# A change to a kernel

A Trainium2 kernel in Tile. Each change is traced through the code before it is run; then its result is given, and at the end why.

## The inputs

From the reference program:

~~~python
D_MODEL = 1024
BATCH = 1
SEQ = 1024
DEPTH = 1
N_M = 4
HD_M = 128
MW = N_M * HD_M
MLSTM_CHUNK = 128
CONV_W = 5
N_A = 4
HD_A = 64
AW = N_A * 2 * HD_A
D_MIX = MW + AW
Q_BLOCK = 128
REL_BUCKETS = 32
REL_MAX_DIST = 128
D_FF = 4 * D_MODEL
EPS = 1e-6
C_QK_M = 0
C_V_M = 2 * MW
C_O_M = 3 * MW
C_G = 4 * MW
C_Q_A = C_G + 4 * N_M
C_K_A = C_Q_A + AW
C_V_A = C_K_A + AW
D_IN = C_V_A + AW
kernel_name = 'hybrid_mlstm_diffattn_block'
_drawn_inputs = setup_inputs
def setup_inputs(seed: int = 0) -> dict:
    key = jax.random.key(seed)
    ks = jax.random.split(key, 20)
    f32 = jnp.float32
    nrm = lambda k, s, sc: jax.random.normal(k, s, f32) * sc
    forget_base = jnp.array([0.0, 1.0, 0.0, 1.0], f32)[:, None] * jnp.linspace(3.0, 6.0, N_M, dtype=f32)[None, :]
    return {
        'x': nrm(ks[0], (BATCH, SEQ, D_MODEL), 1.0),
        'norm1_g': 1.0 + nrm(ks[1], (DEPTH, D_MODEL), 0.02),
        'w_in': nrm(ks[2], (DEPTH, D_MODEL, D_IN), D_MODEL ** -0.5),
        'conv_w': nrm(ks[3], (DEPTH, CONV_W, 2 * MW), CONV_W ** -0.5),
        'conv_b': nrm(ks[4], (DEPTH, 2 * MW), 0.01),
        'gate_b': forget_base[None] + nrm(ks[5], (DEPTH, 4, N_M), 0.1),
        'mlstm_norm_g': 1.0 + nrm(ks[6], (DEPTH, MW), 0.02),
        'q_norm_g': 1.0 + nrm(ks[7], (DEPTH, HD_A), 0.02),
        'k_norm_g': 1.0 + nrm(ks[8], (DEPTH, HD_A), 0.02),
        'lambdas': nrm(ks[9], (DEPTH, 4, HD_A), 0.1),
        'diff_norm_g': 1.0 + nrm(ks[10], (DEPTH, AW), 0.02),
        'rel_bias': nrm(ks[11], (REL_BUCKETS, N_A), 0.5),
        'w_out': nrm(ks[12], (DEPTH, D_MIX, D_MODEL), D_MIX ** -0.5),
        'norm2_g': 1.0 + nrm(ks[13], (DEPTH, D_MODEL), 0.02),
        'w_ff1': nrm(ks[14], (DEPTH, D_MODEL, D_FF), D_MODEL ** -0.5),
        'w_ff2': nrm(ks[15], (DEPTH, D_FF, D_MODEL), D_FF ** -0.5),
    }
def setup_inputs(seed=0):
    import zlib
    import numpy as np
    out = dict(_drawn_inputs(seed))
    spreads = {}
    factors = {'conv_b': 8.0,
     'mlstm_norm_g': 7.942,
     'q_norm_g': 5.437,
     'k_norm_g': 5.831,
     'lambdas': 5.165,
     'diff_norm_g': 5.466,
     'norm2_g': 3.322}
    for name, (base, spread) in spreads.items():
        noise = np.random.default_rng([zlib.crc32(name.encode()), seed]).standard_normal(out[name].shape)
        drawn = base * np.exp(spread * noise) if base else spread * noise
        out[name] = __import__('jax').numpy.asarray(drawn.astype(out[name].dtype))
    for name, factor in factors.items():
        out[name] = (out[name] * factor).astype(out[name].dtype)
    return out
~~~

## The kernel

This version passes the check below. Parts that the changes do not touch are left out, as marked.

~~~python
import heapq
import math
from contextlib import ExitStack, nullcontext
import concourse.bass as bass
import concourse.tile as tile
from concourse import mybir
from concourse._compat import with_exitstack
from concourse.masks import make_identity
F32 = mybir.dt.float32
F32R = mybir.dt.float32r
AF = mybir.ActivationFunctionType
ALU = mybir.AluOpType
# ... lines 13 to 16 left out
KT = D // P
NC = S // P
NH = 4
HB = 512
# ... lines 21 to 40 left out
class Plan:
    def __init__(self):
        self.jobs = []
    def job(self, how, reads, writes, due=None, behind=()):
        self.jobs.append([how, reads, writes, due, behind])
    def run(self):
        jobs, n = self.jobs, len(self.jobs)
        before = [set() for _ in jobs]
        after = [set() for _ in jobs]
# ... lines 50 to 76 left out
        latest, at, t = [None] * n, {}, 4.9
# ... lines 78 to 96 left out
        while left:
            best = []
            for i in left:
                if any(k not in end for k in before[i]):
                    continue
                for e, (c, f) in jobs[i][0].items():
                    ready = max([end[k][0] + (0.0 if end[k][1] == e else lag[end[k][1]]) for k in before[i]] + [0.0])
                    best.append((max(ready, free[e]), latest[i], i, e, c, f))
# ... lines 105 to 117 left out
            out.append((start, len(out), f))
# ... lines 119 to 121 left out
def hybrid_block_kernel(ctx: ExitStack, tc: tile.TileContext, xT, xR, w_v, w_k, w_c, w_va, w_qg, w_o, w_1, w_2, w_2q, vec, rel, outT):
# ... lines 123 to 152 left out
    def add_to(dst, src):
        nc.gpsimd.dma_start(dst, src, accum_op=ALU.add, max_dma_last_dim=4096)
# ... lines 155 to 215 left out
    wraw = w2ctx.enter_context(tc.tile_pool(reuse_waits="tile", name="wraw", bufs=1))
    for i in range(2):
        wraw.tile([P, 1056], F32, tag="raw", name=f"raw_first{i}", bufs=2)
    wraw.tile([P, 56], F32, name="between")
    wpools, wsize = [], (2176, 2176, 2176, 2048, 2176)
    for name, slots, ctx2 in (("wpool2", (0, 1), w2ctx), ("wpool3", (2, 3, 4), wctx)):
        wpools.append(ctx2.enter_context(tc.tile_pool(reuse_waits="tile", name=name, bufs=1)))
# ... lines 223 to 228 left out
    def w_tiles(name, n=1024):
        i = wturn[0] % (5 if len(wpools) == 2 else 2)
        wturn[0] += 1
        raw = wraw.tile([P, 1056], F32, tag="raw", name=f"raw_{name}", bufs=2)
        return *w_both(i, name, n), raw
    def wstage(name, lo_eng, n=1024):
        hi, lo, raw = w_tiles(name, n)
        def load(src, at, n):
            sl = slice(at, at + n)
            nc.sync.dma_start(raw[:, sl], src[:, sl])
            with issued():
                nc.scalar.activation(hi[:, sl], raw[:, sl], AF.Copy)
            lo_eng.tensor_tensor(lo[:, sl], raw[:, sl], hi[:, sl].bitcast(F32), op=ALU.subtract)
# ... lines 242 to 249 left out
    kgp = kgctx.enter_context(tc.tile_pool(reuse_waits="tile", name="kgp", bufs=1, side="right"))
# ... lines 251 to 255 left out
    with tc.tile_pool(reuse_waits="tile", name="ps0", bufs=1, space=PSUM) as ps0:
# ... lines 257 to 261 left out
        sub, add, mult = ALU.subtract, ALU.add, ALU.mult
        plan = Plan()
        job = plan.job
        def half(tag, name):
# ... lines 266 to 272 left out
        x12, x21 = ([half(f"{g}{j}", f"xt{g}{j}") for j in range(4)] for g in ("xc", "xb"))
# ... lines 274 to 277 left out
        stp.tile([P, 32], F32, name="above")
        hs = gp.tile([P, 4, HB], F32, tag="z1", name="hs")
        hs = [hs[:, j] for j in range(4)]
        kt = [wraw.tile([P, 1056], F32, tag="raw", name=f"raw_k{i}", bufs=2) for i in range(2)]
# ... lines 282 to 295 left out
        def add_in(reads, writes, dst, x, kb=512, behind=()):
            job({"POOL": (kb, lambda: nc.gpsimd.dma_start(dst(), x(), accum_op=add))}, reads + writes, writes, None, behind)
# ... lines 298 to 325 left out
        def split(dst, x, at, name, g=None, both=True):
# ... lines 327 to 342 left out
        W = {}
# ... lines 344 to 353 left out
        def wsplit2(name, slots, j, x, at, first=False):
# ... lines 355 to 362 left out
        def product(to, a, an, name, slots, start, stop, first=False):
# ... lines 364 to 449 left out
        def keep(t):
            if t == 0:
                u2.append(kgp.tile([P, 4, HB], F32, tag="z1", name="u2"))
# ... lines 453 to 475 left out
        def keep3(t):
            vr[4 + t] = half(f"xb{t}", f"vr{4 + t}")
# ... lines 478 to 507 left out
        def load_x21(j):
            x21b[j] = half(f"xc{j}", f"xtx{j}")
# ... lines 510 to 524 left out
        def query_load(i):
            raw = wraw.tile([P, 1056], F32, tag="raw", name=f"raw_qa{i}", bufs=2)
            raw = raw.rearrange("p (i n) -> p i n", i=2)
            nc.sync.dma_start(raw, w_qg[i].rearrange("p (i n) -> p i n", i=2))
            wqg[i] = [None, None, raw]
        for i, slot in enumerate((0, 1, 2, 4)):
# ... lines 531 to 612 left out
    clock, table, made = [0.0], [], []
    def when(t, f, *args):
        heapq.heappush(table, (t + moved.get(len(made), 0.0), len(made), f, args))
        made.append(t)
    def tick():
        clock[0] += 1
        while table and table[0][0] < clock[0]:
            _, _, f, args = heapq.heappop(table)
            f(*args)
    def proj(src, name):
        earlier.append(copied[0])
        whi, wlo = wsplit(src, name)
        p = psA.tile([P, S], F32, tag="pj", name=f"pj_{name}")
        for half in range(2):
            sl = slice(half * HB, (half + 1) * HB)
# ... lines 628 to 633 left out
    def head_norm(pool, src, z, t, name):
# ... lines 635 to 645 left out
        ends.append(lambda: nc.vector.tensor_tensor(z8, z8, ss[:, :, None].to_broadcast([P, 8, 64]), op=ALU.mult))
# ... lines 647 to 694 left out
    def key_norm(t):
# ... lines 696 to 708 left out
        ends.append(end)
# ... lines 710 to 746 left out
        for (rows, _), at in zip(dirs, (P - 1, 0)):
# ... lines 748 to 788 left out
        for (rows, _), at in zip(dirs, (P - 1, 0)):
# ... lines 790 to 807 left out
    kgp2 = zz2ctx.enter_context(tc.tile_pool(reuse_waits="tile", name="kgp2", bufs=1, side="right"))
# ... lines 809 to 811 left out
    zs.append(kgp2.tile([P, 4, HB], F32, name="z2"))
    z1 = gp.tile([P, 4, HB], F32, tag="z1", name="z1")
    pqa = {}
    for t in range(NC):
# ... lines 816 to 837 left out
        if t == 0:
            pending.append(head_turn(kgp2, "zz", 4, zs[0], 0, False))
        if t in (2, 3, 4, 5):
            distance_bias(t - 2, out.ins)
        if t == 4:
            pending.append(head_turn(kgp2, "zz", 4, zs[1], 1, False))
            pending.append(head_turn(kgp2, "zz", 4, zs[2], 0, True))
# ... lines 845 to 872 left out
    W, PJ = {}, {4: pj0}
    need = []
    for x in fill:
        if x < 8:
            need.append((begin_at[x], x))
# ... lines 878 to 883 left out
    def w_hi(x):
        hi, _, raw = W[x]
        act(hi[:, 0:1024], raw[:, 0:1024], AF.Copy)
    def w_lo(x):
        hi, lo, raw = W[x]
        nc.gpsimd.tensor_tensor(lo[:, 0:1024], raw[:, 0:1024], hi[:, 0:1024].bitcast(F32), op=ALU.subtract)
# ... lines 890 to 899 left out
    def g_room(h):
        raw = wraw.tile([P, 1056], F32, tag="raw", name=f"raw_o{h}", bufs=2)
        hi, lo = w_both(h, f"o{h}")
        gate_w[h][0] = hi, lo, raw
        nc.sync.dma_start(raw[:, 0:1024], w_c[8 + h])
    def g_hi(h):
        hi, _, raw = gate_w[h][0]
        act(hi[:, 0:1024], raw[:, 0:1024], AF.Copy)
    def g_lo(h):
        hi, lo, raw = gate_w[h][0]
        nc.vector.tensor_tensor(lo[:, 0:1024], raw[:, 0:1024], hi[:, 0:1024].bitcast(F32), op=ALU.subtract)
# ... lines 911 to 1083 left out
    for n, t in enumerate((0.3, 0.3, 0.3, 3.9, 3.9, 6.3, 6.3, 9.4)):
        heapq.heappush(table, (t, 10**6 + n, next, (gate_steps, None)))
# ... lines 1086 to 1109 left out
        for j, k, some in turn:
# ... lines 1111 to 1125 left out
    def columns(x):
        PJ[x] = p = psA.tile([P, S], F32, tag="pj", name=f"pj_c{x}")
        for half in range(2):
            sl = slice(half * HB, (half + 1) * HB)
# ... lines 1130 to 1140 left out
    while table:
# ... lines 1142 to 1158 left out
    for tag, bufs in (("pl", 2), ("pav", 1), ("pw", 1)):
# ... lines 1160 to 1163 left out
    for half in range(2):
        for h in range(NH):
            head = Item()
            for qi in range(4):
                it = Item()
                it.h, it.half, it.qi, it.qb, it.head = h, half, qi, 4 * half + qi, head
                items.append(it)
    def att_load(it):
        h, half, hd = it.h, it.half, it.head
        hd.q = tpool.tile([P, 2, HB], F32R, tag="q", name=f"q{half}{h}", bufs=2)
        nc.gpsimd.dma_start(hd.q, q_dram[h][half])
        hd.kk = tpool.tile([P, 2, S], F32R, tag="kk", name=f"kk{half}{h}", bufs=2)
        for g in range(2):
            nc.gpsimd.dma_start(hd.kk[:, :, g * HB : (g + 1) * HB], k_dram[h][g])
        hd.toe = tpool.tile([P, NTOE], F32, tag="toe", name=f"toe{half}{h}", bufs=2)
        first = h * 2048 + 128 * (4 - 4 * half)
        nc.sync.dma_start(hd.toe, bass.AP(tensor=bt_dram.tensor, offset=bt_dram.offset + first, ap=[[1, P], [1, NTOE]]))
    def att_load_v(it):
        h, half, hd = it.h, it.half, it.head
        hd.v = tpool.tile([P, NC, P], F32, tag="v", name=f"v{half}{h}", bufs=2)
# ... lines 1184 to 1220 left out
        it.ats[j2] = at = tpool.tile([P, HB], F32, tag="at", name=f"at{it.qb}{it.h}{j2}", bufs=4)
# ... lines 1222 to 1230 left out
        it.on = tpool.tile([P, P], F32, tag="on", name=f"on{it.qb}{it.h}", bufs=6)
# ... lines 1232 to 1238 left out
    def att_turn(items, V):
        h, half = items[0].h, items[0].half
        po = psB.tile([P, HB], F32, tag="pw" if (half, h) == (0, 2) else "pav", name=f"pt{half}{h}")
# ... lines 1242 to 1244 left out
    def att_hi(it, V):
        V["mv"] = mv = mix[it.half][NH + it.h].rearrange("p i (b t) -> p i b t", t=P)
# ... lines 1247 to 1252 left out
    def load_mix(half):
        for h in range(NH):
            mix[half][h] = opool.tile([P, 2, HB], F32R, tag=f"mix{h}", name=f"mix{half}{h}")
            nc.gpsimd.dma_start(mix[half][h], mx_dram[h][half])
    r2, acc = {}, {}
    def row_norms(half):
        pc = psF.tile([P, HB], F32, tag="q2", name=f"pr2{half}")
        for t in range(4):
            nc.tensor.matmul(pc[:, t : t + 1], acc[half][:, t * P : (t + 1) * P], ones[:, 0:1], start=True, stop=True)
        rc = mpool2.tile([P, 4], F32, tag="rc", name=f"rc2{half}")
# ... lines 1263 to 1265 left out
        p = psF.tile([P, HB], F32, tag="q3", name=f"pb2{half}")
        for t in range(4):
            nc.tensor.matmul(p[:, t * P : (t + 1) * P], rc[:, t : t + 1].to_broadcast([P, P]), ident, start=True, stop=True)
        r2[half] = mpool2.tile([P, HB], F32, tag=("v", "w")[half], name=f"r2{half}")
        nc.vector.tensor_copy(r2[half], p)
# ... lines 1271 to 1281 left out
    def split_ahead(tiles, src, lo_eng, t, pre, floor=-99.0):
        T = {}
# ... lines 1284 to 1288 left out
        def lo():
            h, l, raw = T[0]
            lo_eng.tensor_tensor(l[:, 0:1024], raw[:, 0:1024], h[:, 0:1024].bitcast(F32), op=ALU.subtract)
# ... lines 1292 to 1296 left out
    def gate_pieces():
        w_at = [A["PF"] + 4 * h * A["PS"] for h in range(NH)]
        for h in range(NH):
            T = gate_w[h] if h < 2 else split_ahead(lambda h=h: w_tiles(f"o{h}"), w_c[8 + h], nc.gpsimd, w_at[h], "P")
# ... lines 1301 to 1333 left out
    def swap():
# ... lines 1335 to 1338 left out
        ypool = ctx.enter_context(tc.tile_pool(reuse_waits="tile", name="ypool", bufs=1))
# ... lines 1340 to 1342 left out
        opool = cctx.enter_context(tc.tile_pool(reuse_waits="tile", name="opool", bufs=1))
# ... lines 1344 to 1346 left out
    def w_out(n, half=0):
        raw = opool.tile([P, 1024], F32, tag="raw", name=f"raw_wo{half}{n}", bufs=2)
        hi = opool.tile([P, 1024], F32R, tag="woh", name=f"hi_wo{half}{n}", bufs=3)
        return hi, opool.tile([P, 1024], F32R, tag="wol", name=f"lo_wo{half}{n}", bufs=3), raw
    def first_half():
        sl = slice(0, HB)
        for n in range(KT):
            t = A["OF"] + 2 * n * A["OS"]
            T = split_ahead(lambda n=n: w_out(n), w_o[n], nc.gpsimd, t, "O")
# ... lines 1356 to 1402 left out
    def push(x):
        heapq.heappush(table, x)
    def at_times(slots, transfers):
        for (f, *args), t in zip(transfers, slots):
            push((t, 10**6 + 200 + len(table), f, args))
# ... lines 1408 to 1415 left out
    when(A["SW"], swap)
    first_half()
    for n, it in enumerate(items):
        item_pieces(n, it)
    def h_part(V, n, first, end):
        if first == 0:
            V[0] = psum1(n)
        k_order = (4, 5, 6, 0, 1, 2, 3, 7)
        hi, lo, _ = V["w"][0]
        for j in range(first, end):
            k = k_order[j]
            kt = slice(k * P, (k + 1) * P)
            mm3(V[0], hi[:, kt], lo[:, kt], mix[1][k][:, 0], mix[1][k][:, 1], j == 0, j == KT - 1)
    def h_room(n):
        nc.sync.dma_start(y[1][n], xT[n][:, HB:])
    def h_add(V, n):
        nc.vector.tensor_tensor(y[1][n], V[0], y[1][n], op=ALU.add)
    def h_square(V, n):
        if n == 0:
            acc[1] = opool.tile([P, HB], F32, tag="yacc1", name="yacc1")
        V["sq"] = acc[1] if n == 0 else opool.tile([P, HB], F32, tag="ysq", name=f"ysq1{n}", bufs=1)
        nc.scalar.activation(V["sq"], y[1][n], AF.Square)
        nc.scalar.dma_start(y_dram[1][n], y[1][n])
    def h_sum(V, n):
        if n > 0:
            nc.vector.tensor_tensor(acc[1], acc[1], V["sq"], op=ALU.add)
    def psum1(n):
        if n < 2:
            return psB.tile([P, HB], F32, tag=("pw", "pa")[n], name=f"pw1{n}", bufs=n + 1)
        return psF.tile([P, HB], F32, tag=f"q{4 + n % 4}", name=f"pw1{n}")
    when(A["LM"], load_mix, 1)
    u = A["HS"]
    parts_at = {0: ((0, 0, 7), (3.5, 7, 8)), 1: ((1.75, 0, 4), (2.75, 4, 7), (3.75, 7, 8))}
    ends = {0: 3.75, 1: 4.0}
    for n in range(2, KT):
        parts_at[n] = ((2 * n, 0, 4), (2 * n + 1, 4, 8))
        ends[n] = 2 * n + 2.0
    def room_at(n):
        return A["HF"] + u * ends[n - 3] + 0.01 if n > 2 else -99.0
    for n in range(KT):
        t = A["HF"] + u * parts_at[n][0][0]
        V = {"w": split_ahead(lambda n=n: w_out(n, 1), w_o[n], nc.vector, t, "H", room_at(n))}
        for p, first, end in parts_at[n]:
            when(A["HF"] + u * p, h_part, V, n, first, end)
        t = A["HF"] + u * ends[n]
        when(max(t + A["HX"], A["S2"] + 0.02), h_room, n)
        when(t + A["HE"], h_add, V, n)
        if 1 <= n < 7:
            f, *args = coarse_sums("a6")[n - 1]
            push((t + A["HE"] + 0.005, 10**6 + 200 + len(table), add_with, (n, f, *args)))
        when(t + A["HQ"], h_square, V, n)
        when(t + A["HA"], h_sum, V, n)
    def run(until):
        while table and table[0][0] < until:
            _, _, f, args = heapq.heappop(table)
            f(*args)
    run(A["S2"])
    tpool.tile([P, 88], F32, name="above")
    bctx.close()
    mctx2, fctx = ExitStack(), ExitStack()
    mpool2 = mctx2.enter_context(tc.tile_pool(reuse_waits="tile", name="mpool2", bufs=1, side="right"))
    y1pool = mctx2.enter_context(tc.tile_pool(reuse_waits="tile", name="y1pool", bufs=1, side="right"))
    xctx = ExitStack()
    xpool = xctx.enter_context(tc.tile_pool(reuse_waits="tile", name="xpool", bufs=1, side="right"))
    yq.append([y1pool.tile([P, 2, HB], F32, tag=f"y1_{j}", name=f"y1_{j}") for j in range(KT // 2)])
    y.append([yq[1][n // 2][:, n % 2] for n in range(KT)])
    def parts(pool, name, shape, tag=None, bufs=1):
        return [pool.tile(shape, F32R, tag=f"{tag or name}{x}", name=f"{name}{x}", bufs=bufs) for x in "hl"]
    def cut_hi(dst, src, idx=slice(None)):
        nc.scalar.activation(dst[0][idx], src, AF.Copy)
    def cut_lo(dst, src, idx=slice(None)):
        nc.vector.tensor_tensor(dst[1][idx], src, dst[0][idx].bitcast(F32), op=ALU.subtract)
    def cut(*args):
        cut_hi(*args)
        cut_lo(*args)
    xf = {i: parts(xpool, f"x{i}", [P, 4, HB]) for i in (1, 2)}
    wa = [parts(mpool2, f"wa{i}", [P, 2, HB]) for i in range(2)]
    wb, we = (parts(mpool2, n, [P, 2, HB]) for n in ("wb", "we"))
    wd = [parts(mpool2, f"wd{i}", [P, HB]) for i in range(2)]
    raw_e, raw_o = {}, {}
# ... lines 1496 to 1501 stand in the diff
        else:
            raw_o[c] = ypool.tile([P, 2, HB], F32, tag="y0_0", name=f"ro{c}")
        nc.sync.dma_start(raw_o[c].rearrange("p a b -> p (a b)"), w_1[2 * c + 1])
    def w_a(c):
        return (*wa, wb, we)[c] if c < 4 else wa[c % 2]
    def normed(l, j):
        for n in (2 * j, 2 * j + 1):
            nc.vector.scalar_tensor_tensor(y[l][n], y[l][n], g2[:, n : n + 1], r2[l], op0=ALU.mult, op1=ALU.mult)
    def block(k, l):
        return [yq[l][2 * k], yq[l][2 * k + 1]]
    def x_part(i, src, j):
        return xf[i], src[j], (slice(None), slice(2 * j, 2 * j + 2))
    psctx.close()
    psF = ctx.enter_context(tc.tile_pool(reuse_waits="tile", name="psF", bufs=1, space=PSUM))
    norms = row_norms(0)
    when(A["N0"], next, norms)
    when(A["N1"], next, norms, None)
    for j in range(4):
        t = A["XN"] + j * A["XD"]
        when(t, normed, 0, j)
        when(t + A["XH"], lambda a: cut_hi(*a), x_part(1 + j // 2, block(j // 2, 0), j % 2))
        when(t + A["XL"], lambda a: cut_lo(*a), x_part(1 + j // 2, block(j // 2, 0), j % 2))
        t = A["WN"] + j * A["WD"]
        when(A["RE"] if j < 2 else t - 2 * A["WD"] + A["WL"] + 0.01, load_e, j)
        when(t, lambda c: cut_hi(w_a(c), raw_e[c]), j)
        when(t + A["WL"], lambda c: cut_lo(w_a(c), raw_e[c]), j)
    run(1e9)
    order.close()
    cctx.close()
    x2pool = fctx.enter_context(tc.tile_pool(reuse_waits="tile", name="x2pool", bufs=1))
    xf |= {i: parts(x2pool, f"x{i}", [P, 4, HB]) for i in (3, 6, 5, 7, 4)}
    order = ctx.enter_context(ExitStack())
    order.enter_context(tc.manual_schedule())
    moved = {
        15: 0.182, 117: 0.641, 118: 0.463, 119: -0.067, 125: 0.086, 127: 2.061, 131: 1.462, 137: -0.345, 139: -0.54,
        147: -0.499, 159: -0.024, 403: 0.444, 404: 0.722, 405: 0.71, 406: 0.304, 417: -0.257, 418: -0.02,
        446: -0.049, 478: 0.543, 581: 0.182, 600: 0.109, 654: 0.417, 655: 0.138, 656: 0.274, 663: 0.859, 668: 0.021,
        670: -0.17, 677: 0.348, 682: 1.979,
    }
    table = []
    def when(t, f, *args):
        table.append((t + moved.get(len(table), 0.0), len(table), f, args))
    bank = {}
    def product(p, wf, wi, i, start, stop):
        for k in range(4):
            kt = slice(k * P, (k + 1) * P)
            wh, wl = (x[wi][:, kt] for x in wf)
            xh, xl = (x[:, k] for x in xf[i])
            go = start and k == 0
            nc.tensor.matmul(p, wh, xh, start=go, stop=False, skip_group_check=True)
            nc.tensor.matmul(p, wh, xl, start=False, stop=False, skip_group_check=True)
            nc.tensor.matmul(p, wl, xh, start=False, stop=stop and k == 3, skip_group_check=True)
    def psum(c, x):
        q = 4 * (c % 2) + x
        if x == 0 and c < N_FIRST:
            q = (0, 1, 4, 5, 6, 7)[c]
        bank[c, x] = psF.tile([P, HB], F32, tag=f"q{q}", name=f"m{c}_{x}")
        return bank[c, x]
    at = lambda i: (slice(None), i)
    ops = {
        1: lambda c: product(psum(c, 0), w_a(c), at(0), 1, True, True),
        2: lambda c: product(bank[c, 0], w_a(c), at(1), 2, False, True),
        6: lambda c: product(psum(c, 1), wb, at(0), 6, True, True),
        5: lambda c: product(psum(c, 2), we, at(1), 5, True, True),
        7: lambda c: product(psum(c, 3), we, at(0), 7, True, True),
        3: lambda c: product(bank[c, 2], wb, at(1), 3, False, True),
        4: lambda c: product(bank[c, 3], wd[c % 2], at(slice(None)), 4, False, True),
    }
    ends_at, begin = {}, {}
    for c in range(N_FIRST):
        when(max(2 * c - 1, 0), ops[1], c)
        ends_at[1, c] = max(2 * c, 1)
        t = min(2 * c + 2, 2 * N_FIRST - 1)
        when(t, ops[2], c)
        ends_at[2, c] = t + 1
    t = 2 * N_FIRST
    for c in range(N_PAIR):
        begin[c] = t
        last = (1, 6, 2, 5, 7, 3, 4)
        for i in (6, 5, 7, 3, 4) if c < N_FIRST else last if c == N_PAIR - 1 else (1, 6, 5, 7, 2, 3, 4):
            when(t, ops[i], c)
            t += 1
            ends_at[i, c] = t
    begin[N_PAIR] = T2 = t
    t1, tv, tw, sq1, sq2, gs1, gs2 = {}, {}, {}, {}, {}, {}, {}
    sub, add = ALU.subtract, ALU.add
    def mlp_tile(tag, c, bufs=1):
        return mpool2.tile([P, HB], F32, tag=tag, name=f"{tag}_{c}", bufs=bufs)
    def store(i, c, src, eng=nc.sync):
        eng.dma_start(g_dram[i - 1][c // 2][c % 2], src)
    def relu2(t, src=None, to=None):
        nc.scalar.activation(t, t if src is None else src, AF.Relu)
        nc.scalar.activation(t, t, AF.Square)
        if to is not None:
            store(*to, t, nc.scalar)
    def keep1(c):
        t1[c] = mlp_tile("x1", c, 2)
        nc.scalar.activation(t1[c], bank[c, 0], AF.Copy)
    def first_sq1(c):
        sq1[c] = mlp_tile("w" if c in (3, 5) else "v", f"s{c}")[:, None]
        relu2(sq1[c][:, 0], bank[c, 0], (1, c))
    def new_sq1(c):
        sq1[c] = y1pool.tile([P, 2, HB], F32, tag="y1_0", name=f"sq1_{c}")
    def s11(c):
        new_sq1(c)
        relu2(sq1[c][:, 0], bank[c, 0], (1, c))
    def again_x1(c):
        t1[c] = mlp_tile("x1", f"b{c}", 2)
        nc.sync.dma_start(t1[c], x_dram[c])
    def again_s11(c):
        new_sq1(c)
        nc.sync.dma_start(sq1[c][:, 0], g_dram[0][c // 2][c % 2])
    def make_v(c):
        tv[c] = mlp_tile("v", c)
        nc.vector.tensor_tensor(tv[c], bank[c, 1], t1[c], op=sub)
    def make_w(c):
        tw[c] = mlp_tile("w", c)
        nc.vector.tensor_tensor(tw[c], tv[c], bank[c, 2], op=sub)
    def c22(c):
        pool, tag = (ypool, "y0_1") if c in (1, 3, 5) else (y1pool, "y1_1")
        sq2[c] = pool.tile([P, 2, HB], F32, tag=tag, name=f"sq2_{c}")
        nc.vector.tensor_tensor(sq2[c][:, 1], tw[c], bank[c, 3], op=sub)
    def c12(c):
        nc.vector.tensor_tensor(sq1[c][:, 1], bank[c, 2], tv[c], op=sub)
    def c21(c):
        nc.vector.tensor_tensor(sq2[c][:, 0], tv[c], bank[c, 3], op=sub)
    def sums1(c):
        gs1[c] = y1pool.tile([P, 2, HB], F32, tag="y1_2", name=f"gs1_{c}")
        nc.vector.tensor_tensor(gs1[c][:, 0], sq2[c][:, 1], sq1[c][:, 1], op=sub)
        nc.vector.tensor_tensor(gs1[c][:, 1], sq1[c][:, 0], sq1[c][:, 1], op=sub)
    def sums2(c):
        gs2[c] = y1pool.tile([P, 2, HB], F32, tag="y1_3", name=f"gs2_{c}")
        nc.vector.tensor_tensor(gs2[c][:, 0], sq2[c][:, 1], gs1[c][:, 1], op=add)
    def sums3(c):
        nc.vector.tensor_tensor(gs2[c][:, 1], gs2[c][:, 0], sq2[c][:, 0], op=sub)
    for c in range(N_PAIR):
        e = {i: ends_at[i, c] + 0.01 for i in ops}
        when(e[1], keep1, c)
        if c < N_FIRST:
            when(e[1] + 0.6, lambda c: nc.sync.dma_start(x_dram[c], t1[c]), c)
            when(e[2], first_sq1, c)
            when(begin[c] - (0.6 if c > 0 else 2), again_x1, c)
            when(begin[c] + 1.2, again_s11, c)
        else:
            when(e[2], s11, c)
        when(e[6], make_v, c)
        when(e[5], make_w, c)
        when(e[7], c22, c)
        when(e[7] + 0.3, lambda c: relu2(sq2[c][:, 1], to=(3, c)), c)
        d = c == N_PAIR - 1
        late = 1.35 if d else 0
        when(e[3] + late, c12, c)
        when(e[3] + 0.3 + late, lambda c: relu2(sq1[c][:, 1]), c)
        when(e[4] + late, c21, c)
        when(e[4] + 0.3 + late, lambda c: relu2(sq2[c][:, 0], to=(2, c)), c)
        when(e[4] + (7.5 if d else 0.28), sums1, c)
        when(e[4] + (10.5 if d else 0.8), sums2, c)
        when(e[4] + (14 if d else 1.3 if c + 1 < N_FIRST else 1.4), sums3, c)
        for d, i, f in ((0.9, 7, lambda c: gs1[c][:, 0]), (0.95, 5, lambda c: gs1[c][:, 1]),
# ... lines 1661 to 1672 stand in the diff
        "d": lambda c: (wd[c % 2], raw_o[c][:, 1]),
        "u": lambda c: (wb, raw_e[c][:, 0], at(0)),
        "3": lambda c: (wb, raw_e[c][:, 1], at(1)),
        "e": lambda c: (we, raw_o[c]),
    }
    def when_cut(hi, lo, x, c):
        when(hi, lambda: cut_hi(*parts_of[x](c)))
        when(lo, lambda: cut_lo(*parts_of[x](c)))
    def when_sum(t, f, c):
        when(t, f, c)
    for n in range(1, N_PAIR):
        b = begin[n - 1]
        if n == 1:
            when_cut(b + 2.2, b + 2.5, "d", n)
            when(b + 2.5, sum_s, n)
            when(b + 2.6, sum_7, n)
            when(b + 3.1, sum_u, n)
            when_cut(b + 3.45, b + 4.3, "u", n)
            when(b + 4.4, sum_3, n)
            when_cut(b + 3.8, b + 5.35, "e", n)
            when_cut(b + 5.4, b + 5.9, "3", n)
        elif n <= N_FIRST:
            when_cut(b + 0.9, b + 1.55, "d", n)
            when(b + 1.6, sum_s, n)
            when(b + 2.3, sum_7, n)
            when(b + 2.31, sum_u, n)
            when_cut(b + 2.55, b + 2.8, "u", n)
            when(b + 3.3, sum_3, n)
            when_cut(b + 2.9, b + 3.55, "e", n)
            when_cut(b + 4.02, b + 4.25, "3", n)
        else:
            when_cut(b + 2.5, b + 3.3, "d", n)
            when(b + 3.35, sum_s, n)
            when(b + 4.3, sum_7, n)
            when(b + 4.35, sum_u, n)
            when(b + 4.4, sum_3, n)
            when_cut(b + 5.3, b + 5.6, "e", n)
            when_cut(b + 5.8, b + 6.2, "u", n)
            when_cut(b + 7.5, b + 8.1, "3", n)
        if n >= N_FIRST:
            when_cut(b + 1.5, b + 2.1, "a", n)
        if n + 2 < N_PAIR:
            when(begin[n] + (0.95 if n == 1 else -0.4 if n <= N_FIRST else 1.2), load_e, n + 2, n + 2 < N_FIRST)
            when(begin[n] + (0.95 if n == 1 else -0.8), load_o, n + 2)
    b11, b21, b12, b22 = block(0, 0), block(1, 0), block(0, 1), block(1, 1)
    def diff(out, a, b, op, j):
        nc.vector.tensor_tensor(out[j], a[j], b[j], op=op)
    norms = row_norms(1)
    when(0.95, next, norms)
    when(1.95, next, norms, None)
    for j, t in enumerate((2.4, 3.6, 4.1, 4.6)):
        when(t, normed, 1, j)
    when(0.1, load_e, 4)
    when(0.2, load_o, 0)
    when_cut(3.0, 3.2, "a", 4)
    when(3.1, load_e, 5)
    when_cut(5.0, 5.15, "a", 5)
    when(5.0, load_e, 0, True)
    when(7.0, load_e, 1, True)
    def when_x(hi, lo, i, src, j):
        when(hi, lambda: cut_hi(*x_part(i, src, j)))
        when(lo, lambda: cut_lo(*x_part(i, src, j)))
    for j in range(2):
        d = 0.45 * j
        when(5.6 + d, diff, b11, b11, b12, sub, j)
        when_x(5.1 + d, 6.5 + d, 3, b22, j)
        when(7.4 + d, diff, b12, b22, b12, sub, j)
        when(8.3 + d, diff, b22, b22, b11, add, j)
        when_x(8.9 + d, 9.2 + d, 6, b22, j)
        when_x(6.9 + d, 10.95 + d, 5, b11, j)
        when_x(9.9 + d, 12.9 + d, 7, b12, j)
        when(14.02 + 2 * d, diff, b21, b22, b21, sub, j)
        when_x(14.3 + 2 * d, 14.5 + 2 * d, 4, b21, j)
    when_cut(8.2, 10.05, "d", 0)
    when(10.1, sum_s, 0)
# ... lines 1748 to 1754 stand in the diff
    when(12.5, load_o, 2)
    when(13.2, load_e, 2, True)
    NJ = N_PAIR // 2
    P_ORDER = (1, 2, 7, 5, 6, 4, 3)
    U2 = 1.035
    steps = []
    coarse = [(one, 0, j) for one in (6, 7, 5) for j in range(NJ)]
    for two in (1, 2, 3, 4):
        if two == 1:
            steps += [coarse.pop(0)]
        for n, p in enumerate(P_ORDER):
            steps += [(two, p, q) for q in range(2)]
            if (two, n) not in ((2, 6), (3, 6), (4, 1), (4, 3), (4, 6)) and coarse:
                steps += [coarse.pop(0)]
    step_at, t = [], T2
    for i, p, _ in steps:
        step_at.append(t)
        t += U2 if p else 2
    step_at.append(t)
    nth, rank = {}, []
    for i, p, _ in steps:
        rank.append(nth.setdefault(p > 0, 0))
        nth[p > 0] += 1
    place = {x: s for s, x in enumerate(steps)}
    end_of = {i: step_at[max(s for s, x in enumerate(steps) if x[0] == i) + 1] for i in range(1, 8)}
    zpools = {}
    wide, zbx = {}, {}
    def open_za():
        xctx.close()
        zpools["a"] = mctx2.enter_context(tc.tile_pool(reuse_waits="tile", name="zapool", bufs=1, side="right"))
        wide[1] = [zpools["a"].tile([P, 4, 2, HB], F32, tag=f"A{q}", name=f"wide1{q}") for q in range(2)]
    def open_z():
        fctx.close()
        zpools["z"] = ctx.enter_context(tc.tile_pool(reuse_waits="tile", name="zpool", bufs=1))
        zp["w"].append(parts(zpools["z"], "zw", [P, 2, HB]))
        zp["g"].append(parts(zpools["z"], "zg", [P, 2, HB]))
    def add_row(x):
        table.append(x)
    copier[0] = nc.sync
    def pairs(first, each, what):
        for n, (copy, more) in enumerate(zip(*what)):
            for x, d in ((copy, -2.6), (more, 0)):
                table.append((first + each * n + d, 10**6 + len(table), x[0], x[1:]))
    pairs(44.2, 3.4, [coarse_sums(f"{x}6")[6:] + coarse_sums(f"{x}3") + coarse_sums(f"{x}5") for x in "ca"])
    when(ends_at[2, N_PAIR - 1], open_za)
    when(T2, open_z)
    zp = {"w": list(wa), "g": [we, wb]}
    def zparts(x, s):
        return zp[x][s % 3]
    def z_tile(name, tag, bufs=1, pool="z"):
        return zpools[pool].tile([P, 2, HB], F32, tag=tag, name=name, bufs=bufs)
    def four(x):
        return x.rearrange("p a b -> p (a b)").rearrange("p (j n) -> p j n", n=256)
    def open_wide(i):
        pool, tag = ("z", "B") if i in (2, 4) else ("a", "A")
        wide[i] = [zpools[pool].tile([P, 4, 2, HB], F32, tag=f"{tag}{q}", name=f"wide{i}{q}") for q in range(2)]
    def load_wide(i, j):
        nc.sync.dma_start(wide[i][j // 4][:, j % 4], g_dram[i - 1][j].rearrange("c p t -> p c t"))
    def load_half(i, j, th):
        sl = slice(th * 256, (th + 1) * 256)
        nc.sync.dma_start(wide[i][j // 4][:, j % 4, :, sl], g_dram[i - 1][j][:, :, sl].rearrange("c p t -> p c t"))
    def quarter(i, q, b, th):
        return wide[i][q][:, :, b, th * 256 : (th + 1) * 256]
    operand = {1: (0, 0), 2: (1, 0), 5: (0, 0), 6: (0, 0), 7: (0, 1), 3: (1, 1), 4: (0, 0)}
    def wide_sum(i, p, q):
        b11, b12, b21, b22 = (quarter(i, q, *x) for x in ((0, 0), (0, 1), (1, 0), (1, 1)))
        out, x, y, op = {5: (b11, b11, b12, sub), 6: (b11, b22, b11, add), 7: (b12, b22, b12, sub), 4: (b11, b11, b21, sub)}[p]
        nc.vector.tensor_tensor(out, x, y, op=op)
    zraw, graw = {}, {}
    held = {}
    def load_w(s):
        i, p, x = steps[s]
        if p == 1 and i in (1, 3) or s == 0:
            t = mpool2.tile([P, 2, HB], F32, tag="re" if s == 0 or x == 0 else "ro", name=f"zw{s}", bufs=2 if s == 0 or x == 0 else 1)
        elif p == 1:
            t = z_tile(f"zw{s}", "rc", 2)
        else:
            t = z_tile(f"zw{s}", "zt", 4)
        if p == 1:
            held[i, x] = t
# ... lines 1835 to 1839 left out
    def more_w(s):
# ... lines 1841 to 1843 left out
        nc.gpsimd.dma_start(four(zraw[s]), w2_fine(i, *{7: (1, 0), 6: (1, 1), 3: (0, 1), 5: (1, 0)}[p], q), accum_op=add)
# ... lines 1845 to 1897 left out
    def add_rest(d, row, half, k):
        for n in range(2):
            nc.gpsimd.dma_start(d[k][:, n], y_dram[half][4 * row + 2 * k + n], accum_op=add)
# ... lines 1901 to 1904 left out
    def out_pair(d, row, half, k):
        for n in range(2):
            nc.sync.dma_start(outT[4 * row + 2 * k + n][:, half * HB : (half + 1) * HB], d[k][:, n])
# ... lines 1908 to 2033 left out
    for _, _, f, args in sorted(table, key=lambda x: x[:2]):
        f(*args)
    mpool2.tile([P, 80], F32, name="above2")
    mctx2.close()
def _buckets():
# ... lines 2039 to 2042 left out
    for i in range(2047):
# ... lines 2044 to 2046 left out
        else:
            runs.append([b, i, i + 1])
    return runs
def kernel(x, norm1_g, w_in, conv_w, conv_b, gate_b, mlstm_norm_g, q_norm_g, k_norm_g, lambdas,
# ... lines 2051 to 2083 left out
    ins = {
# ... lines 2085 to 2092 left out
        "w_1": ctile(np.asarray(w_ff1)[0]),
# ... lines 2094 to 2100 left out
    for name, a in ins.items():
        arrays[f"in_{name}_dram"] = a
        args.append(nc.dram_tensor(f"in_{name}_dram", a.shape, mybir.dt.from_np(a.dtype), kind="ExternalInput").ap())
# ... lines 2104 to 2109 left out
~~~

## The check

Each version is built for the chip and then run in the instruction-level simulator with its race detector on. The run must end, and the outputs must be finite and agree with the reference within bounds. A version can fail by a data race, a semaphore race, a deadlock, NaN or inf, wrong values, a read of memory that it has not written, or a refusal by the build. The simulator fills memory that was never written with NaN and refuses most reads of bytes that still belong to an earlier tile. Tile gives a tile its slot at its first write; tiles of one tag take their slots in the order in which the code first writes them, while other ready work may be reordered; a deadlock over slots is found when the kernel is built.

## Change 1, to the kernel above

~~~diff
--- before.py
+++ after.py
@@ -1496,6 +1496,11 @@
     def load_e(c, again=False):
         raw_e[c] = mpool2.tile([P, 2, HB], F32, tag="re", name=f"re{c}{'b' if again else ''}", bufs=2)
         nc.sync.dma_start(raw_e[c].rearrange("p a b -> p (a b)"), w_1[2 * c])
+        if again and c < 2:
+            for half, n in ((0, 2), (1, 0), (0, 3), (1, 2), (1, 3)):
+                add_block(raw_e, c, half, n)
+    def add_block(raw, c, half, n):
+        nc.gpsimd.dma_start(raw[c][:, half], w_1[2 * c + n // 2][:, n % 2 * HB : (n % 2 + 1) * HB], accum_op=ALU.add)
     def load_o(c):
         if c % 2 == 0:
             raw_o[c] = mpool2.tile([P, 2, HB], F32, tag="ro", name=f"ro{c}")
@@ -1661,12 +1666,20 @@
                         (1.3, 6, lambda c: gs2[c][:, 0]), (1.9, 4, lambda c: gs2[c][:, 1])):
             when(e[4] + d + (10 if c == N_PAIR - 1 and i == 6 else 14 if c == N_PAIR - 1 else 0), lambda c, i, f: store(i, c, f(c)), c, i, f)
     def sum_s(c):
+        if c < 2:
+            return add_block(raw_o, c, 1, 2)
         nc.vector.tensor_tensor(raw_o[c][:, 1], raw_o[c][:, 0], raw_o[c][:, 1], op=add)
     def sum_7(c):
+        if c < 2:
+            return add_block(raw_o, c, 0, 0)
         nc.vector.tensor_tensor(raw_o[c][:, 0], raw_o[c][:, 0], raw_e[c][:, 0], op=add)
     def sum_u(c):
+        if c < 2:
+            return None
         nc.vector.tensor_tensor(raw_e[c][:, 0], raw_e[c][:, 0], raw_o[c][:, 1], op=add)
     def sum_3(c):
+        if c < 2:
+            return None
         nc.vector.tensor_tensor(raw_e[c][:, 1], raw_e[c][:, 1], raw_e[c][:, 0], op=add)
     parts_of = {
         "a": lambda c: (w_a(c), raw_e[c]),
@@ -1748,7 +1761,7 @@
     when(10.2, sum_7, 0)
     when(10.3, sum_u, 0)
     when_cut(10.5, 10.9, "u", 0)
-    when_cut(10.95, 11.8, "e", 0)
+    when_cut(12.0, 12.6, "e", 0)
     when(12.3, sum_3, 0)
     when_cut(12.4, 12.7, "3", 0)
     when(12.2, load_o, 1)
~~~

### Trace

1. Hunks in order.
 - Hunk 1: `load_e` with `again and c < 2` issues five accumulating DMAs from the GpSimd queue into `raw_e[c]` (pool `mpool2`, tag "re", two slots). The new helper `add_block` adds a [128, 512] piece of `w_1` to one half of a raw tile.
 - Hunk 2: `sum_s` and `sum_7` for c < 2 become accumulating DMAs into `raw_o[c]`. `raw_o[0]` is tag "ro", one slot; `raw_o[1]` is ypool tag "y0_0". `sum_u` and `sum_3` become empty for c < 2.
 - Hunk 3: the "e" cut of c = 0 moves from 10.95/11.8 to 12.0/12.6.

2. Values. Name the loaded pieces e0, e1 = halves of `w_1[2 * c]` and o0, o1 = halves of `w_1[2 * c + 1]`. `w_1[2 * c + n // 2][:, n % 2 * HB : ...]` gives n = 0 e0, n = 2 o0, n = 3 o1.
 - Before: `sum_s` makes o0+o1; `sum_7` makes o0+e0; `sum_u` makes e0+o0+o1; `sum_3` makes e1+e0+o0+o1.
 - After: half 0 of `raw_e` gets n = 2, 3: e0+o0+o1. Half 1 gets n = 0, 2, 3: e1+e0+o0+o1. `add_block(raw_o, c, 1, 2)` makes o1+o0; `add_block(raw_o, c, 0, 0)` makes o0+e0.
 - All four agree except for the order of fp32 rounding.

3. Does any reader still need the plain `raw_e[0]` or `raw_e[1]` after the early sums? The "a" cuts of c = 0..3 run in the earlier phase on the first loads, with `again` False. `when_cut(b + 1.5, b + 2.1, "a", n)` needs n >= N_FIRST. The old `sum_7` read `raw_e[c][:, 0]` plain; the new one reads DRAM. The remaining readers are "u" (half 0) and "3" (half 1), which want the finished sums. For c = 2..5, `again` may be true but `c < 2` is not, and their sums stay on VectorE. Closed.

4. Legality. The destination is an [128, 512] fp32 SBUF slice and the source a [128, 512] DRAM slice. `w_1` is loaded into F32 tiles through `nc.sync`, so no cast arises; the Trainium skill's DMA page ties accumulation to the GpSimd queue, which is used. `add_block` is defined after `load_e` but before any call, and `ALU` is global. `raw_e[c]` is wholly written by the sync load first.

5. Can the accumulates lose additions? The same page warns that an accumulate reads its destination and writes later, so another access to those bytes must wait on the completion semaphore. Here two or three additions go to the same half. All are traced Tile instructions writing the same tile region, so write-after-write dependencies give waits on the full increments: load, then n = 2, then n = 3 on half 0; likewise half 1. The "u" cut at 10.5 and "3" at 12.4 are traced after them and wait as reads after writes. No order of the GpSimd queue is relied on.

6. Does the "d" cut see o1 before it is summed? For c = 0, `when_cut(8.2, 10.05, "d", 0)` precedes `when(10.1, sum_s, 0)`, and the DMA waits on both readers. For c = 1, shifts in `moved` must be indexed. Counting: 12 + 100 whens for products put the epilogue at 112. It has 6 × 20 + 10 × 17 = 290, so n = 1 starts at 402. Entries 403 to 406 are then d-lo, `sum_s`, `sum_7`, `sum_u`; with begin[0] = 12 they land at 14.944, 15.222, 15.31, 15.404. d-lo still precedes `sum_s`, and "e" hi at 15.8 follows `sum_7`. The number of `when` calls is unchanged, so no index slides.

7. Hunk 3 raises the slot question. `load_o(2)` at 12.5 makes a new "ro" tile with one slot, while "e" lo of c = 0, now at 12.6, still reads `raw_o[0]`. In traced order the new tile's first write comes before the old tile's last read. Does this deadlock, or clobber the old bytes?
 - Clobber: the release of `raw_o[0]` depends on all its accessors, including the 12.6 read, so the sync DMA must wait for it.
 - Shifts: continuing the count, n = 1..5 take 14 each (402..471), n = 6..13 take 16 each (472..599), n = 14 and 15 take 14 each (600..627). The norm rows, loads and "a" cuts are 628..642, the two j turns 643..670. Then d 671, 672; `sum_s` 673; `sum_7` 674; `sum_u` 675; u 676, 677; e 678, 679; `sum_3` 680; "3" 681, 682; `load_o` 683, 684; `load_e(2)` 685. `moved` has no 678, 679 or 684, so the inversion is real.

8. Can a wait cycle form? The sync queue stalls at `load_o(2)` until VectorE's "e" lo.
 - That instruction needs ScalarE's "e" hi (12.0), the two GpSimd accumulates (10.1, 10.2) and earlier VectorE work.
 - The accumulates need d-lo (10.05) and `load_o(0)` (0.2). The GpSimd queue ahead of them holds the raw_e additions of 5.0 and 7.0, which need sync loads issued at those times, before `load_o(2)`.
 - No sync transfer stands between 12.5 and 12.6: `again_x1(0)` is at 10, `again_s11(0)` at 13.2, `load_o(1)` at 12.2. So nothing that "e" lo needs sits behind the stalled DMA.
 - The scheduler must accept such an inversion. The passing code holds a wider one: index 682, `"3"` lo of c = 0, gets +1.979 and runs at 14.679, while `load_e(2, True)` at 13.2 takes the slot of that same `raw_e[0]` (order 4, 5, 0b, 1b, 2b over two slots). That is the same shape on the same two queues, sync waiting for a later-traced VectorE read. The new one spans 0.1 and closes by that acyclic chain.

9. "re" slots at the early loads: 0b at 5.0 takes the slot of 4, whose cuts are at 3.0/3.2. 1b at 7.0 takes that of 5, cut at 5.0/5.15. The additions write only after those loads. The 2b load waits for "3" lo of c = 0, which needs the additions of 5.0; no GpSimd instruction before them waits on 2b.

10. `we` and `raw_o[1]`. The "e" cut writes `we` by 12.6; `ops[5]` of c = 0 reads it at 13 and `ops[7]` at 14, so it is early enough. Its earlier use as `w_a(3)` ends with `ops[2]` of c = 3 at 9. `load_o(1)` at 12.2 still follows the last read of `y0_0`, x5 lo at 10.95. The accumulates into it at 15.222 and 15.31 follow that load by dependency, and the one at 15.222, into half 1, follows d-lo too.

11. Bank use, pool sizes and PSUM are untouched; no tile is added. The riskiest access is the 12.6 read of `raw_o[0]` behind `load_o(2)`. It is closed by the release depending on `cut_lo` and by no sync transfer lying in that cut's ancestry after 12.5. The sums are algebraically equal and ordered by tracked dependencies, so the forecast is a pass, with the slot inversion as the residual risk.

Verdict before the run: it passes the check (chance of passing: 82 in 100).

### Result

The version passed the check.

## Why change 1 passed

A near version deadlocked:

~~~text
DeadlockException: Deadlock detected!
Tile re2_6130 (needed by I-6131, InstDMACopy from kernel.py::1498) is waiting for a slot of tag 're' of pool 'mpool2' (bufs=2); all of that tag's slots are held by re0_5976, re1_5978.
If the tiles on a line above must be live at the same time, raise bufs= for their tag or give some of them another tag.
  line 2125, in kernel: with tile.TileContext(nc) as tc:
~~~

From that version to this one:

~~~diff
--- before.py
+++ after.py
@@ -1497,4 +1497,9 @@
         raw_e[c] = mpool2.tile([P, 2, HB], F32, tag="re", name=f"re{c}{'b' if again else ''}", bufs=2)
         nc.sync.dma_start(raw_e[c].rearrange("p a b -> p (a b)"), w_1[2 * c])
+        if again and c < 2:
+            for half, n in ((0, 2), (1, 0), (0, 3), (1, 2), (1, 3)):
+                add_block(raw_e, c, half, n)
+    def add_block(raw, c, half, n):
+        nc.gpsimd.dma_start(raw[c][:, half], w_1[2 * c + n // 2][:, n % 2 * HB : (n % 2 + 1) * HB], accum_op=ALU.add)
     def load_o(c):
         if c % 2 == 0:
@@ -1663,17 +1668,17 @@
     def sum_s(c):
         if c < 2:
-            return
+            return add_block(raw_o, c, 1, 2)
         nc.vector.tensor_tensor(raw_o[c][:, 1], raw_o[c][:, 0], raw_o[c][:, 1], op=add)
     def sum_7(c):
         if c < 2:
-            return
+            return add_block(raw_o, c, 0, 0)
         nc.vector.tensor_tensor(raw_o[c][:, 0], raw_o[c][:, 0], raw_e[c][:, 0], op=add)
     def sum_u(c):
         if c < 2:
-            return
+            return None
         nc.vector.tensor_tensor(raw_e[c][:, 0], raw_e[c][:, 0], raw_o[c][:, 1], op=add)
     def sum_3(c):
         if c < 2:
-            return
+            return None
         nc.vector.tensor_tensor(raw_e[c][:, 1], raw_e[c][:, 1], raw_e[c][:, 0], op=add)
     parts_of = {
@@ -1726,16 +1731,4 @@
     def diff(out, a, b, op, j):
         nc.vector.tensor_tensor(out[j], a[j], b[j], op=op)
-    def add_block(raw, c, half, n):
-        nc.gpsimd.dma_start(raw[c][:, half], w_1[2 * c + n // 2][:, n % 2 * HB : (n % 2 + 1) * HB], accum_op=add)
-    def by_transfer(t, raw, c, *adds):
-        for half, n in adds:
-            table.append((t, 10**6 + len(table), add_block, (raw, c, half, n)))
-    chain = (0, 2), (1, 0), (0, 3), (1, 2), (1, 3)
-    by_transfer(2.5, raw_o, 0, (0, 0))
-    by_transfer(5.05, raw_e, 0, *chain)
-    by_transfer(7.05, raw_e, 1, *chain)
-    by_transfer(10.07, raw_o, 0, (1, 2))
-    by_transfer(12.25, raw_o, 1, (0, 0))
-    by_transfer(begin[0] + 2.55, raw_o, 1, (1, 2))
     norms = row_norms(1)
     when(0.95, next, norms)
~~~

The risk is which tile `raw_e[c]` names when the added transfers are traced. Tag "re" has two slots, and early loads leave `raw_e[0]` and `raw_e[1]` bound to re0 and re1 until `load_e(c, True)` rebinds them. Here the five `add_block(raw_e, c, half, n)` calls stand inside `load_e`, right after the rebinding and its load, so they always hit the new tile. The sums stay in existing `when` rows, so no index into `moved` slides.

The near version put 14 rows (1+5+5+1+1+1) straight into `table` before the norm rows. `when` looks up `moved.get(len(table), 0.0)`, so rows 641 and 642, the repeat loads of c = 0 and 1, became 655 and 656. With 0.138 and 0.274 they ran at 5.138 and 7.274, after the chains at 5.05 and 7.05. Those chains wrote the old re0 and re1, keeping both alive past the first load of re2. The message names exactly these: re2 waits, re0 and re1 hold the slots. The two slots of the tag come from the code's `bufs=2` and the message; that a slot stays held until its tile's last access is the release rule of step 7; the cause of the late access is recounted from the code.

The moved "e" cut is the same in both versions.

On a chip. No chip run of this version is shown, and a pass in the simulator leaves that open.

The trace in hindsight. The forecast was right. Step 6 decided it with "The number of `when` calls is unchanged, so no index slides", and step 4 with "`raw_e[c]` is wholly written by the sync load first"; the near version kept the `when` calls but slid their indices with rows put straight into `table`, and its chains ran before the repeat loads had rebound `raw_e[0]` and `raw_e[1]`. Recounted: rows 402, 628 and 643..670 hold, as do 14.944, 15.222, 15.31, 15.404 and 14.679. Step 11 named the 12.6 read of `raw_o[0]` as riskiest; the pass settles that this inversion against `load_o(2)` at 12.5 builds. It also settles, in the simulator, the order of the chained accumulates in step 5. The counts rest on N_FIRST = 6 and N_PAIR = 16, whose definitions are left out.

To carry over. When a change adds rows to a schedule whose time corrections are looked up by row number, recount which rows the corrections now reach; then check that each added access still runs after the call that rebinds its tile's name.
